# The short convolution of the SSD branch (phase `ab_xbc`): its taps divided between the Scalar and Vector engines, with a new handshake and the schedule around it

A Trainium2 kernel in raw Bass, reviewed for correctness before it was run.

## The reference

~~~python
import math
import jax, jax.numpy as jnp
from jax import lax
import numpy as np
D_MODEL = 1024
BATCH = 1
SEQ = 512
DEPTH = 2
DEC_BATCH = 1
DEC_SEQ = 32
PAST_LEN = 1024
CHUNK = 64
KEY_BLOCK = 16
N_AB = (DEPTH + 1) // 2
N_C = DEPTH // 2
D_A = D_MODEL
P_A = 64
H_A = D_A // P_A
N_A = 128
G_A = 2
CONV_K = 4
CONV_DIM_A = D_A + 2 * G_A * N_A
H_B = 4
DK_B = D_MODEL // 2 // H_B
DV_B = D_MODEL // H_B
GLA_LOWRANK = 16
GLA_GATE_NORM = 16.0
HGRN_EXPAND = 128
H_C = D_MODEL // HGRN_EXPAND
DK_C = HGRN_EXPAND
DV_C = D_MODEL // H_C
D_C = H_C * DK_C
D_FF = 2816
EPS = 1e-6
TINY = 1e-30
IN_AB = D_A + CONV_DIM_A + H_A + 2 * H_B * DK_B + 2 * H_B * DV_B + GLA_LOWRANK
IN_C = 2 * D_C + 2 * H_C * DV_C
F32 = jnp.float32
kernel_name = 'hybrid_ssd_gla_hgrn2_macaron_stream'
def pad_time(a, tp):
    return jnp.pad(a, [(0, 0), (0, tp - a.shape[1])] + [(0, 0)] * (a.ndim - 2))
def blocks(a, size):
    bsz, tp = a.shape[0], a.shape[1]
    return jnp.moveaxis(a.reshape((bsz, tp // size, size) + a.shape[2:]), 1, 0)
def unblocks(a):
    a = jnp.moveaxis(a, 0, 1)
    return a.reshape((a.shape[0], a.shape[1] * a.shape[2]) + a.shape[3:])
def split_cols(a, sizes):
    return jnp.split(a, np.cumsum(sizes)[:-1].tolist(), axis=-1)
def masked_decay(diff, mask):
    return jnp.where(mask, jnp.exp(jnp.where(mask, diff, 0.0)), 0.0)
def rms_norm(x, w):
    xf = x.astype(F32)
    y = xf * lax.rsqrt(jnp.mean(xf * xf, axis=-1, keepdims=True) + EPS)
    return (y * w.astype(F32)).astype(x.dtype)
def swiglu(x, w_gu, w_down):
    gate, up = jnp.split(x @ w_gu, 2, axis=-1)
    return (jax.nn.silu(gate) * up) @ w_down
def causal_dwconv(u, buf, w, b):
    ext = jnp.concatenate([buf.astype(u.dtype), u], axis=1)
    out = lax.conv_general_dilated(ext, w[:, None, :].astype(u.dtype), (1,), 'VALID',
                                   dimension_numbers=('NWC', 'WIO', 'NWC'),
                                   feature_group_count=u.shape[-1])
    return out + b, ext[:, -(CONV_K - 1):]
def ssd_scan(x, dt, a, bm, cm, h0):
    bsz, t, nh, hp = x.shape
    ng, ns = bm.shape[2], bm.shape[3]
    hpg = nh // ng
    tp = -(-t // CHUNK) * CHUNK
    xs = (blocks(pad_time(x, tp).reshape(bsz, tp, ng, hpg, hp), CHUNK),
          blocks(pad_time(dt, tp).reshape(bsz, tp, ng, hpg), CHUNK),
          blocks(pad_time(bm, tp), CHUNK),
          blocks(pad_time(cm, tp), CHUNK))
    a = a.reshape(ng, hpg)
    mask = jnp.tril(jnp.ones((CHUNK, CHUNK), dtype=bool))[None, :, :, None, None]
    def step(h, blk):
        xb, dtb, bb, cb = blk
        cum = jnp.cumsum(dtb * a, axis=1)
        decay = masked_decay(cum[:, :, None] - cum[:, None, :], mask)
        xdt = xb * dtb[..., None]
        cbs = jnp.einsum('bign,bjgn->bijg', cb, bb)
        y = jnp.einsum('bijg,bijgh,bjghp->bighp', cbs, decay, xdt)
        y = y + jnp.einsum('bign,bghpn,bigh->bighp', cb, h, jnp.exp(cum))
        h_new = (h * jnp.exp(cum[:, -1])[..., None, None]
                 + jnp.einsum('bjgn,bjgh,bjghp->bghpn', bb, jnp.exp(cum[:, -1:] - cum), xdt))
        return h_new, y
    h_t, ys = lax.scan(step, h0.reshape(bsz, ng, hpg, hp, ns), xs)
    return unblocks(ys).reshape(bsz, tp, nh, hp)[:, :t], h_t.reshape(bsz, nh, hp, ns)
def gated_la_scan(q, k, v, log_g, s0):
    t = q.shape[1]
    tp = -(-t // KEY_BLOCK) * KEY_BLOCK
    xs = tuple(blocks(pad_time(a, tp), KEY_BLOCK) for a in (q, k, v, log_g))
    mask = jnp.tril(jnp.ones((KEY_BLOCK, KEY_BLOCK), dtype=bool))[None, :, :, None, None]
    def step(s, blk):
        qb, kb, vb, gb = blk
        b = jnp.cumsum(gb, axis=1)
        decay = masked_decay(b[:, :, None] - b[:, None, :], mask)
        att = jnp.einsum('bihk,bijhk,bjhk->bijh', qb, decay, kb)
        o = (jnp.einsum('bijh,bjhv->bihv', att, vb)
             + jnp.einsum('bihk,bhkv->bihv', qb * jnp.exp(b), s))
        b_end = b[:, -1]
        s_new = (s * jnp.exp(b_end)[..., None]
                 + jnp.einsum('bjhk,bjhv->bhkv', kb * jnp.exp(b_end[:, None] - b), vb))
        return s_new, o
    s_t, outs = lax.scan(step, s0, xs)
    return unblocks(outs)[:, :t], s_t
def mixer_ab(u, ssm_h, conv_buf, gla_s, p, j):
    bsz, t, _ = u.shape
    z, xbc, dt, q, k, v, g, glr = split_cols(
        u @ p['ab_w_in'][j],
        [D_A, CONV_DIM_A, H_A, H_B * DK_B, H_B * DK_B, H_B * DV_B, H_B * DV_B, GLA_LOWRANK])
    xbc, conv_new = causal_dwconv(xbc, conv_buf, p['ssm_conv_w'][j], p['ssm_conv_b'][j])
    xbc = jax.nn.silu(xbc).astype(F32)
    xs, bm, cm = split_cols(xbc, [D_A, G_A * N_A, G_A * N_A])
    xs = xs.reshape(bsz, t, H_A, P_A)
    dt = jax.nn.softplus(dt.astype(F32) + p['ssm_dt_bias'][j])
    a = -jnp.exp(p['ssm_a_log'][j].astype(F32))
    y, ssm_new = ssd_scan(xs, dt, a, bm.reshape(bsz, t, G_A, N_A), cm.reshape(bsz, t, G_A, N_A),
                          ssm_h.astype(F32))
    y = (y + p['ssm_d'][j][:, None] * xs).reshape(bsz, t, D_A) * jax.nn.silu(z.astype(F32))
    y = rms_norm(y.reshape(bsz, t, G_A, D_A // G_A),
                 p['ssm_norm_w'][j].reshape(G_A, D_A // G_A)).reshape(bsz, t, D_A)
    q = q.astype(F32).reshape(bsz, t, H_B, DK_B) * DK_B ** -0.5
    k = k.astype(F32).reshape(bsz, t, H_B, DK_B)
    v = v.astype(F32).reshape(bsz, t, H_B, DV_B)
    gk = jax.nn.log_sigmoid((glr @ p['gla_w_gk'][j] + p['gla_b_gk'][j]).astype(F32)) / GLA_GATE_NORM
    o, gla_new = gated_la_scan(q, k, v, gk.reshape(bsz, t, H_B, DK_B), gla_s.astype(F32))
    o = rms_norm(o, p['gla_norm_w'][j]).reshape(bsz, t, H_B * DV_B) * jax.nn.silu(g.astype(F32))
    out = jnp.concatenate([y, o], axis=-1).astype(u.dtype) @ p['ab_w_out'][j]
    return out, ssm_new.astype(ssm_h.dtype), conv_new, gla_new.astype(gla_s.dtype)
def hgrn_lower_bounds(logits):
    s = jax.nn.softmax(logits.astype(F32), axis=0)
    return jnp.cumsum(s, axis=0) - s[0]
def mixer_c(u, s0, p, j, lb):
    bsz, t, _ = u.shape
    q, f, i, g = split_cols(u @ p['c_w_in'][j], [D_C, D_C, H_C * DV_C, H_C * DV_C])
    f = f.astype(F32)
    sig = jax.nn.sigmoid(f)
    forget = lb + (1.0 - lb) * sig
    log_f = jnp.log(jnp.maximum(forget, TINY))
    k = 1.0 - forget
    q = jax.nn.silu(q.astype(F32))
    o, s_new = gated_la_scan(q.reshape(bsz, t, H_C, DK_C), k.reshape(bsz, t, H_C, DK_C),
                             i.astype(F32).reshape(bsz, t, H_C, DV_C),
                             log_f.reshape(bsz, t, H_C, DK_C), s0.astype(F32))
    o = rms_norm(o, p['hgrn_norm_w'][j]).reshape(bsz, t, H_C * DV_C) * jax.nn.silu(g.astype(F32))
    return o.astype(u.dtype) @ p['c_w_out'][j], s_new.astype(s0.dtype)
def trunk(x, ssm0, conv0, gla0, hgrn0, p):
    lbs = hgrn_lower_bounds(p['hgrn_lb_logits'])
    new_ssm, new_conv, new_gla, new_hgrn = [], [], [], []
    h = x
    for l in range(DEPTH):
        h = h + 0.5 * swiglu(rms_norm(h, p['norm_ffn1'][l]), p['ffn1_w_gu'][l], p['ffn1_w_down'][l])
        u = rms_norm(h, p['norm_mix'][l])
        j = l // 2
        if l % 2 == 0:
            m, s_ssm, s_conv, s_gla = mixer_ab(u, ssm0[j], conv0[j], gla0[j], p, j)
            new_ssm.append(s_ssm)
            new_conv.append(s_conv)
            new_gla.append(s_gla)
        else:
            m, s_h = mixer_c(u, hgrn0[j], p, j, lbs[j])
            new_hgrn.append(s_h)
        h = h + m
        h = h + 0.5 * swiglu(rms_norm(h, p['norm_ffn2'][l]), p['ffn2_w_gu'][l], p['ffn2_w_down'][l])
    y = rms_norm(h, p['norm_final'])
    return y, jnp.stack(new_ssm), jnp.stack(new_conv), jnp.stack(new_gla), jnp.stack(new_hgrn)
def setup_inputs(seed: int = 0) -> dict:
    key = jax.random.key(seed)
    keys = list(jax.random.split(key, 40))
    def nrm(shape, scale):
        return scale * jax.random.normal(keys.pop(), shape, F32)
    def gain(shape):
        return 1.0 + 0.02 * jax.random.normal(keys.pop(), shape, F32)
    dt0 = jnp.exp(jax.random.uniform(keys.pop(), (N_AB, H_A), F32, math.log(1e-3), math.log(1e-1)))
    a_log = jnp.log(jax.random.uniform(keys.pop(), (N_AB, H_A), F32, 1.0, 16.0))
    w_out_ab = D_A + H_B * DV_B
    return {
        'x_prompt': nrm((BATCH, SEQ, D_MODEL), 1.0),
        'x_sample': nrm((DEC_BATCH, DEC_SEQ, D_MODEL), 1.0),
        'state_ssm': nrm((N_AB, DEC_BATCH, H_A, P_A, N_A), 0.05),
        'state_conv': nrm((N_AB, DEC_BATCH, CONV_K - 1, CONV_DIM_A), 1.0),
        'state_gla': nrm((N_AB, DEC_BATCH, H_B, DK_B, DV_B), 0.5),
        'state_hgrn': nrm((N_C, DEC_BATCH, H_C, DK_C, DV_C), 0.5),
        'norm_ffn1': gain((DEPTH, D_MODEL)),
        'ffn1_w_gu': nrm((DEPTH, D_MODEL, 2 * D_FF), D_MODEL ** -0.5),
        'ffn1_w_down': nrm((DEPTH, D_FF, D_MODEL), D_FF ** -0.5),
        'norm_mix': gain((DEPTH, D_MODEL)),
        'ab_w_in': nrm((N_AB, D_MODEL, IN_AB), D_MODEL ** -0.5),
        'ssm_conv_w': nrm((N_AB, CONV_K, CONV_DIM_A), CONV_K ** -0.5),
        'ssm_conv_b': nrm((N_AB, CONV_DIM_A), 0.02),
        'ssm_dt_bias': dt0 + jnp.log(-jnp.expm1(-dt0)),
        'ssm_a_log': a_log,
        'ssm_d': gain((N_AB, H_A)),
        'ssm_norm_w': gain((N_AB, D_A)),
        'gla_w_gk': nrm((N_AB, GLA_LOWRANK, H_B * DK_B), GLA_LOWRANK ** -0.5),
        'gla_b_gk': nrm((N_AB, H_B * DK_B), 0.02),
        'gla_norm_w': gain((N_AB, DV_B)),
        'ab_w_out': nrm((N_AB, w_out_ab, D_MODEL), w_out_ab ** -0.5),
        'c_w_in': nrm((N_C, D_MODEL, IN_C), D_MODEL ** -0.5),
        'hgrn_lb_logits': nrm((N_C, D_C), 1.0),
        'hgrn_norm_w': gain((N_C, DV_C)),
        'c_w_out': nrm((N_C, H_C * DV_C, D_MODEL), (H_C * DV_C) ** -0.5),
        'norm_ffn2': gain((DEPTH, D_MODEL)),
        'ffn2_w_gu': nrm((DEPTH, D_MODEL, 2 * D_FF), D_MODEL ** -0.5),
        'ffn2_w_down': nrm((DEPTH, D_FF, D_MODEL), D_FF ** -0.5),
        'norm_final': gain((D_MODEL,)),
    }
def reference(x_prompt, x_sample, state_ssm, state_conv, state_gla, state_hgrn,
              norm_ffn1, ffn1_w_gu, ffn1_w_down, norm_mix, ab_w_in, ssm_conv_w, ssm_conv_b,
              ssm_dt_bias, ssm_a_log, ssm_d, ssm_norm_w, gla_w_gk, gla_b_gk, gla_norm_w, ab_w_out,
              c_w_in, hgrn_lb_logits, hgrn_norm_w, c_w_out, norm_ffn2, ffn2_w_gu, ffn2_w_down,
              norm_final):
    p = dict(norm_ffn1=norm_ffn1, ffn1_w_gu=ffn1_w_gu, ffn1_w_down=ffn1_w_down, norm_mix=norm_mix,
             ab_w_in=ab_w_in, ssm_conv_w=ssm_conv_w, ssm_conv_b=ssm_conv_b, ssm_dt_bias=ssm_dt_bias,
             ssm_a_log=ssm_a_log, ssm_d=ssm_d, ssm_norm_w=ssm_norm_w, gla_w_gk=gla_w_gk,
             gla_b_gk=gla_b_gk, gla_norm_w=gla_norm_w, ab_w_out=ab_w_out, c_w_in=c_w_in,
             hgrn_lb_logits=hgrn_lb_logits, hgrn_norm_w=hgrn_norm_w, c_w_out=c_w_out,
             norm_ffn2=norm_ffn2, ffn2_w_gu=ffn2_w_gu, ffn2_w_down=ffn2_w_down, norm_final=norm_final)
    bp = x_prompt.shape[0]
    dtp = x_prompt.dtype
    y_prompt, ssm_p, conv_p, gla_p, hgrn_p = trunk(
        x_prompt,
        jnp.zeros((N_AB, bp, H_A, P_A, N_A), dtp),
        jnp.zeros((N_AB, bp, CONV_K - 1, CONV_DIM_A), dtp),
        jnp.zeros((N_AB, bp, H_B, DK_B, DV_B), dtp),
        jnp.zeros((N_C, bp, H_C, DK_C, DV_C), dtp),
        p)
    y_sample, ssm_s, conv_s, gla_s, hgrn_s = trunk(x_sample, state_ssm, state_conv, state_gla,
                                                   state_hgrn, p)
    return (y_prompt, y_sample, ssm_p, conv_p, gla_p, hgrn_p, ssm_s, conv_s, gla_s, hgrn_s)
_drawn_inputs = setup_inputs
def setup_inputs(seed=0):
    import zlib
    import numpy as np
    out = dict(_drawn_inputs(seed))
    spreads = {}
    factors = {'state_hgrn': 4.603,
     'norm_ffn1': 3.721,
     'ssm_d': 16.286,
     'ssm_norm_w': 15.265,
     'gla_b_gk': 6.607,
     'gla_norm_w': 22.645,
     'hgrn_norm_w': 54.072,
     'norm_ffn2': 6.143,
     'norm_final': 7.936}
    for name, (base, spread) in spreads.items():
        noise = np.random.default_rng([zlib.crc32(name.encode()), seed]).standard_normal(out[name].shape)
        drawn = base * np.exp(spread * noise) if base else spread * noise
        out[name] = __import__('jax').numpy.asarray(drawn.astype(out[name].dtype))
    for name, factor in factors.items():
        out[name] = (out[name] * factor).astype(out[name].dtype)
    return out
~~~

## The kernel before

This version passed the check below.

Parts that the change does not touch are left out, as marked.

~~~python
from contextlib import ExitStack
import concourse.bass as bass
from concourse import mybir
F = mybir.dt.float32
FR = mybir.dt.float32r
I32 = mybir.dt.int32
ALU = mybir.AluOpType
ACT = mybir.ActivationFunctionType
ds = bass.ds
P = 128
D = 1024
KT = D // P
TP, TS = 512, 32
T = TP + TS
HT = T // 2
CH = 128
NC = TP // CH
TPAD = TP + CH
FF = 2816
FT = FF // P
GROUPS = [(0, 12), (12, 10)]
NXT = 12
HA, PA = 16, 64
COL_Z, COL_XBC, COL_DT, COL_Q, COL_K, COL_V, COL_G, COL_LR = 0, 1024, 2560, 2576, 3088, 3600, 4624, 5648
EPS = 1e-6
TINY = 1e-30
CREDIT = 4
TREE = [64, 32, 16, 8, 4, 2, 1]
LV = len(TREE) + 1
V_F1, V_MIX, V_F2, V_FIN, V_CW, V_CB, V_SN = 0, 16, 32, 48, 56, 104, 116
V_GN, V_HN, V_BG, V_LB = 128, 130, 131, 135
NV = 143
NORM_COL = [V_F1, V_MIX, V_F2, V_F1 + 8, V_MIX + 8, V_F2 + 8, V_FIN]
FIRST = 3
# ... lines 35 to 57 left out
def build(nc, a, o):
    phases, unit_rows = dense_plan()
    plan = {name: (u, n, k) for name, u, n, k in phases}
    with ExitStack() as ctx:
        def sem(name):
            return ctx.enter_context(nc.semaphore(name))
# ... lines 64 to 73 left out
        H = place("H", [KT, T], w)
        XH = place("XH", [KT, T], w, FR)
        XL = place("XL", [KT, T], w, FR)
# ... lines 77 to 80 left out
        RS = place("RS", [T], w)
        LR = place("LR", [T], w)
        HSS = at("HSS", [D], w[0])
        SQ = place("SQ", [T], w)
        ACC = place("ACC", [T], w)
# ... lines 86 to 90 left out
        LB = place("LB", [4, KT], w)
        eps = place("eps", [1], w)
        TRI = place("TRI", [P], w)
        MASK = place("MASK", [5, P], w)
# ... lines 95 to 99 left out
        YF = place("YF", [KT, TPAD], w)
        yout = place("yout", [2, D], w)
        w = [free]
        AH = place("AH", [12, T], w, FR)
        AL = place("AL", [12, T], w, FR)
        TG = place("TG", [T], w)
        TU = place("TU", [T], w)
        AV = place("AV", [T], w)
        w = [free]
        DTG = place("DTG", [T], w)
        WGK = place("WGK", [512], w)
        keep_ab = w[0]
        XC = place("XC", [NXT, T], w)
        YH = at("YH", [KT, T], keep_ab, FR)
        keep_sz = w[0]
        SZ = place("SZ", [KT, T], w)
        YL = at("YL", [KT, T], keep_sz, FR)
        ssd0 = w[0]
        XE = [place(f"XE{b}", [T + 6], w) for b in range(2)]
        CV = [place(f"CV{b}", [T + 3], w) for b in range(2)]
        DTW = place("DTW", [8, T], w)
        XLAST = place("XLAST", [P], w)
# ... lines 122 to 124 left out
        DC = LR
        XCC = place("XCC", [NXT, CH], w)
        DCC = place("DCC", [CH], w)
        DCT = place("DCT", [P], w)
        CE = place("CE", [HA], w)
        EE = place("EE", [HA], w)
        DE = place("DE", [HA], w)
        HIO = at("HIO", [KT, P], w[0])
        XD = place("XD", [D], w)
        HSIO = at("HSIO", [KT, P], w[0])
        XDE = place("XDE", [D], w)
        BT = place("BT", [2 * P], w)
        CBM = place("CBM", [2, CH], w)
        LM = place("LM", [4, 4, CH], w)
        EP = place("EP", [KT, CH], w)
        Y = place("Y", [KT, CH], w)
        RY = place("RY", [2, CH], w)
        assert w[0] >= conv_end
        CLST = place("CLST", [P], w)
        HS = place("HS", [D], w)
        DCOL = place("DCOL", [KT], w)
        D16 = place("D16", [1], w)
        SEL = [at(f"SEL{q}", [4, P], raw_at[q] + 8 * P * 4) for q in range(4)]
        SELP = place("SELP", [KT, P], w)
# ... lines 149 to 151 left out
                st=[4, T], qw=[2, T], kw=[2, T], gw=[T], vw=[nv, TPAD], bw=[T], e1=[T], qe=[2, T], kd=[TPAD],
                xl=[LV - 1, T], vt=[NC + 1, nv * P], kt=[NC + 1, P], att=[NC, CH], s=[NC + 1, nv * P],
                et=[NC + 1], o=[nv, T]).items()}
            m["rh"] = LR
            m["si"] = at(tag + "si", [nv * P], raw_at[2] + 8 * P * 4)
            m["ats"] = at(tag + "ats", [TS], raw_at[3] + 8 * P * 4)
            if nv == 2:
                m["wg"], m["rm"], m["sq"] = SQ, ACC, place(tag + "sq", [nv, T], w)
            else:
                m["gn"], m["rm"] = SQ, place(tag + "rm", [T], w)
                m["gs"], m["sq"] = m["gw"], m["st"][:, 1:2, :]
            m["end"], m["nv"] = w[0], nv
            return m
        GM = scan_memory("g_", keep_ab, 2)
        w = [GM["end"]]
        ON = place("ON", [KT, T], w)
        w = [keep_ab]
        GOH = place("GOH", [KT, T], w, FR)
        GOL = place("GOL", [KT, T], w, FR)
        GG = place("GG", [T], w)
        GS = place("GS", [T], w)
        assert w[0] <= GM["end"]
        CM = scan_memory("c_", free, 1)
        w = [CM["end"]]
        COH = place("COH", [KT, T], w, FR)
        COL = place("COL", [KT, T], w, FR)
        PD = ctx.enter_context(nc.psum_tensor("PD", [P, 4, 512], F))
        PM = ctx.enter_context(nc.psum_tensor("PM", [P, 4, 512], F))
        def pair(b):
            return PD[:, 2 * (b % 2):2 * (b % 2) + 2, 0:HT]
        def two(x):
            return x.rearrange("p (s t) -> p s t", s=2)
        def tile(x, m):
            return x[:, ds(m, 1), :].rearrange("p a t -> p (a t)")
        names = """hi_ready lo_ready unit_done pair_read consts_made rows_landed vec_psum vec_ready x_psum h_ready
            xh_ready xl_ready sq_ready acc_done ms_ready rs_ready gate_scaled silu_done act_made ah_ready al_ready
            lowrank_landed lb_in lb_exp small_landed masks_made conv_ready xc_ready z_scaled sz_ready
            dt_abs dt_exp dt_plus dt_log last_rows last_psum last_copied last_stored d_psum selectors
            chunk_copied chunk_turned chunk_dct end_psum end_diff end_exp x_scaled cb_psum cb_masked
            cum_psum cum_diff decay_exp decay_made spread_psum spread_exp y_psum y_gated y_squared y_mean y_rstd
            y_weighted yh_ready yl_ready state_psum state_new h0_psum h0_landed h0_ready hout_psum hout_copied
            hout_stored scan_consts_made st_ready last_taken wg_copied gk_psum pre_act forget_made logs_made b_ready e1_ready
            kd_diff kd_exp kd_ready gk_read v_taken tree_diff tree_exp tree_made turned turned_read level_psum level_placed
            kv_psum s_ready o_psum o_copied o_mean o_rstd o_scaled oh_ready head_out s0_landed sp_stored ss_stored
            g_scaled gs_ready go_made goh_ready gol_ready y_ready yt_psum yt_copied yc_read""".split()
        S = {n: sem(n) for n in names}
        raw_landed = [sem(f"raw_landed{s}") for s in range(4)]
        x_landed = [sem(f"x_landed{s}") for s in range(2)]
        y_stored = [sem(f"y_stored{s}") for s in range(2)]
        passed = {e: sem(f"waits_passed_{e}") for e in ("sp", "act", "dve", "pe", "pool")}
        engines = {"sp": nc.sync, "act": nc.scalar, "dve": nc.vector, "pe": nc.tensor, "pool": nc.gpsimd}
        def hold(e, s, value):
            engines[e].wait_ge(s, value)
            if not isinstance(value, int):
                engines[e].sem_inc(passed[e], 1)
        def states_out(e):
            e.wait_ge(S["last_stored"], 32)
            e.wait_ge(S["hout_stored"], 64)
        def loop(e, lo, hi, body):
            if hi - lo >= 2:
                with engines[e].Fori(lo, hi) as i:
                    body(i)
            elif hi - lo == 1:
                body(lo)
        block = ctx.enter_context(nc.Block())
        @block.sync
        def _(sp):
            sp.wait_ge(S["consts_made"], 1)
            for col, name, pat, n in [
                    (V_F1, "norm_ffn1", "l (c p) -> (l c) p", 16), (V_MIX, "norm_mix", "l (c p) -> (l c) p", 16),
                    (V_F2, "norm_ffn2", "l (c p) -> (l c) p", 16), (V_FIN, "norm_final", "(c p) -> c p", 8),
                    (V_CW, "ssm_conv_w", "o k (c p) -> (o k c) p", 48), (V_CB, "ssm_conv_b", "o (c p) -> (o c) p", 12),
                    (V_SN, "ssm_norm_w", "o (c p) -> (o c) p", 8), (V_GN, "gla_norm_w", "o (c p) -> (o c) p", 2),
                    (V_HN, "hgrn_norm_w", "o (c p) -> (o c) p", 1), (V_BG, "gla_b_gk", "o (c p) -> (o c) p", 4),
# ... lines 226 to 232 left out
            def columns(name, view, start=0, end=None):
                u0, n, k = plan[name]
                def body(i):
                    for b in range(4):
# ... lines 237 to 239 left out
            def ffn(tag, gu, down):
                gu = gu.rearrange("(k p) n -> p k n", p=P)
                for g, (f0, nf) in enumerate(GROUPS):
                    columns(f"{tag}_up{g}", lambda b, i: gu[:, :, ds(i * (2 * P) + ((b % 2) * FF + (f0 + b // 2) * P), P)])
                    dn = down[f0 * P:(f0 + nf) * P, :].rearrange("(k p) n -> p k n", p=P)
                    columns(f"{tag}_down{g}", lambda b, i: dn[:, :, ds(i * (4 * P) + b * P, P)])
            def plain(w, col):
                return lambda b, i: w[:, :, ds(i * (4 * P) + (col + b * P), P)]
            win = a["ab_w_in"][0].rearrange("(k p) n -> p k n", p=P)
            wy = a["ab_w_out"][0][0:D, :].rearrange("(k p) n -> p k n", p=P)
# ... lines 250 to 252 left out
            ffn("l0f1", a["ffn1_w_gu"][0], a["ffn1_w_down"][0])
            u = plan["ab_small"][0]
            load(u, u % 4, win[:, :, COL_DT:COL_DT + HA], KT, HA, 0).then_inc(raw_landed[u % 4], 16)
            load(u, u % 4, win[:, :, COL_LR:COL_LR + 16], KT, 16, 32).then_inc(S["lowrank_landed"], 16)
            columns("ab_xbc", plain(win, COL_XBC), 0, 1)
            sp.wait_ge(S["h_ready"], 2 * KT)
            sp.dma_start(WGK[32:48, :], a["gla_w_gk"][0]).then_inc(S["small_landed"], 16)
            sp.dma_start(DTW[0:HA, 7, 0:1], a["ssm_dt_bias"].rearrange("o h -> h o")).then_inc(S["small_landed"], 16)
            sp.dma_start(DTW[0:HA, 7, 1:2], a["ssm_a_log"].rearrange("o h -> h o")).then_inc(S["small_landed"], 16)
            sp.dma_start(D16[32:48, 0:1], a["ssm_d"].rearrange("o h -> h o")).then_inc(S["small_landed"], 16)
            ssm = "o b (m e) p n -> (e p) (o b m) n"
            for e in range(2):
# ... lines 265 to 299 left out
        def _(pool):
# ... lines 301 to 314 left out
            for n, hf in enumerate(TREE[2:]):
# ... lines 316 to 322 left out
                pool.affine_select(out=right, in_=right, compare_op=ALU.is_ge, fill=0.0, base=hf - 1,
                                   pattern=[[2 * hf, nodes], [0, hf]], channel_multiplier=-1)
            pool.drain().then_inc(S["masks_made"], 1)
            def clear_selectors():
                pool.memset(SELP[:, :, :], 0.0)
# ... lines 328 to 339 left out
            def scan_consts(m):
# ... lines 341 to 347 left out
                pool.drain().then_inc(S["scan_consts_made"], 1)
            def lo(u, i, k):
                hold("pool", S["hi_ready"], u + 4 * i + 1)
                pool.tensor_tensor(wlo[u % 2][:, 0:k, :], raw[u % 4][:, 0:k, :],
                                   whi[u % 2][:, 0:k, :].bitcast(F), ALU.subtract).then_inc(S["lo_ready"], 1)
            MIXERS = (("ab_small", "ab_outo"), ("c_heads", "c_out"))
            def of_vector(u):
                return any(plan[f][0] + 2 <= u < plan[l][0] + plan[l][1] for f, l in MIXERS)
            for name, u0, n, k in phases:
# ... lines 357 to 381 left out
                def body(i):
                    for b in range(min(4, n)):
                        lo(u0 + b, i, k)
                loop("pool", first, max(n // 4, 1), body)
        @block.scalar
        def _(act):
            A = act.activation
            def logs_set():
                act.preload_act_table_set("natural_log_exp_and_others")
            def hi(ps, i, k):
                hold("act", raw_landed[ps % 4], 16 * i + 16 * (ps // 4 + 1))
                if ps == plan["ab_small"][0]:
                    act.wait_ge(S["lowrank_landed"], 16)
                hold("act", S["unit_done"], 4 * i + (ps - 1 + CREDIT))
                A(whi[ps % 2][:, 0:k, :], raw[ps % 4][:, 0:k, :], ACT.Copy).then_inc(S["hi_ready"], 1)
            def run(name, evac):
                u0, n, k = plan[name]
                steps = max(n // 4, 1)
                def body(i):
                    for b in range(min(4, n)):
                        hi(u0 + b + 2, i, k)
                        evac(i, b)
                loop("act", 0, steps - 1, body)
                i = steps - 1
                for b in range(min(4, n)):
                    ahead = u0 + 4 * i + b + 2
                    if ahead < len(unit_rows):
                        hi(ahead, 0, unit_rows[ahead])
                    evac(i, b)
            def x_out(e, m, final=False):
                hold("act", S["h_ready"], m + (e * KT + 1))
                if not final:
                    A(tile(XH, m), tile(H, m), ACT.Copy, scale=vec[:, ds(m + NORM_COL[e], 1)]).then_inc(S["xh_ready"], 1)
                hold("act", S["acc_done"], m + (9 * e + 1))
                A(SQ[:, :], tile(H, m), ACT.Square).then_inc(S["sq_ready"], 1)
            def rms(e):
                logs_set()
                act.wait_ge(S["ms_ready"], e + 1)
                A(two(LR[:, :]), PM[:, 0:2, 0:HT], ACT.Ln, scale=1.0 / D, bias=eps[:, 0:1])
                act.drain()
                A(RS[:, :], LR[:, :], ACT.Exp, scale=-0.5).then_inc(S["rs_ready"], 1)
            hidden = [0]
            def ffn(tag, e, final=False):
                for g, (f0, nf) in enumerate(GROUPS):
                    base = hidden[0]
                    def up(i, b):
                        if b % 2 == 0:
                            hold("act", S["gate_scaled"], 2 * i + (base + b // 2 + 1))
                            A(TG[:, :], TG[:, :], ACT.Silu).then_inc(S["silu_done"], 1)
                        else:
                            hold("act", S["act_made"], 2 * i + (base + b // 2 + 1))
                            A(tile(AH, 2 * i + b // 2), AV[:, :], ACT.Copy).then_inc(S["ah_ready"], 1)
                    run(f"{tag}_up{g}", up)
                    hidden[0] += nf
                    run(f"{tag}_down{g}", (lambda i, b: x_out(e, 4 * i + b, final)) if g else (lambda i, b: None))
                rms(e)
            act.sem_inc(S["xc_ready"], 2)
            act.wait_ge(S["vec_psum"], 1)
            A(vec[:, 0:P], PM[:, 2, 0:P], ACT.Copy)
            A(vec[:, P:NV], PM[:, 2, P:NV], ACT.Copy)
            A(cst[:, :], PM[:, 2, 2 * P:2 * P + 36], ACT.Copy)
            act.drain().then_inc(S["vec_ready"], 1)
            act.wait_ge(S["lb_in"], 1)
            A(LB[:, 1, :], LB[:, 0, :], ACT.Exp).then_inc(S["lb_exp"], 1)
            for u in range(2):
                act.wait_ge(raw_landed[u], 16)
                A(whi[u][:, 0:KT, :], raw[u][:, 0:KT, :], ACT.Copy).then_inc(S["hi_ready"], 1)
            for m in range(KT):
                x_out(0, m)
            rms(0)
            ffn("l0f1", 1)
            run("ab_small", lambda i, b: None)
            def xbc(i, b):
                hold("act", S["conv_ready"], 4 * i + (b + 1))
                A(XC[:, ds(4 * i + b, 1), 0:TP].rearrange("p a t -> p (a t)"), CV[b % 2][:, 0:TP], ACT.Silu)
                A(XC[:, ds(4 * i + b, 1), TP:T].rearrange("p a t -> p (a t)"), CV[b % 2][:, TP + 3:T + 3], ACT.Silu)
                act.drain().then_inc(S["xc_ready"], 1)
            run("ab_xbc", xbc)
            def dt_exps():
                act.wait_ge(S["dt_abs"], 1)
                A(DTW[0:HA, 2, :], DTW[0:HA, 1, :], ACT.Exp, scale=-1.0)
                A(DTW[0:HA, 7, 2:3], DTW[0:HA, 7, 1:2], ACT.Exp)
                act.drain().then_inc(S["dt_exp"], 1)
            def dt_log():
                act.wait_ge(S["dt_plus"], 1)
                A(DTW[0:HA, 4, :], DTW[0:HA, 3, :], ACT.Ln).then_inc(S["dt_log"], 1)
            def small_copies():
                act.wait_ge(S["last_psum"], 1)
                A(CLST[:, :], PM[:, 2, 0:P], ACT.Copy).then_inc(S["last_copied"], 1)
                act.wait_ge(S["d_psum"], 1)
                A(DCOL[:, :], PM[:, 3, 0:KT], ACT.Copy)
                act.wait_ge(S["h0_psum"], 1)
                for b in range(2):
                    A(HSS[:, 512 * b:512 * b + 512], PM[:, b, :], ACT.Copy)
                act.drain().then_inc(S["h0_ready"], 1)
            def z(i, b):
                hold("act", S["z_scaled"], 4 * i + (b + 1))
                A(tile(SZ, 4 * i + b), tile(SZ, 4 * i + b), ACT.Silu).then_inc(S["sz_ready"], 1)
                {1: dt_exps, 2: small_copies, 3: dt_log}.get(4 * i + b, lambda: None)()
            run("ab_z", z)
            def copy_chunk(c, t0, n=CH):
                act.drain()
                hold("act", S["state_new"], c + 1)
                A(XCC[:, :, 0:n], XC[:, :, ds(t0, n)], ACT.Copy)
                A(DCC[:, 0:n], DC[:, ds(t0, n)], ACT.Copy)
                act.drain().then_inc(S["chunk_copied"], 1)
            def chunk_exps(c):
                hold("act", S["end_diff"], c + 1)
                A(EE[:, :], EE[:, :], ACT.Exp)
                A(DE[:, :], DE[:, :], ACT.Exp)
                act.drain().then_inc(S["end_exp"], 1)
                for q in range(4):
                    hold("act", S["cum_diff"], 4 * c + (q + 1))
                    A(LM[:, q], LM[:, q], ACT.Exp).then_inc(S["decay_exp"], 1)
# ... lines 496 to 501 left out
            def chunk_norm(c, t0, n=CH):
                hold("act", S["y_mean"], c + 1)
                ry = RY[:, :, :].rearrange("p g t -> p (g t)")
                A(ry, PM[:, 3, 2 * CH:4 * CH], ACT.Ln, scale=2.0 / D, bias=eps[:, 0:1])
                act.drain()
                A(ry, ry, ACT.Exp, scale=-0.5).then_inc(S["y_rstd"], 1)
                hold("act", S["y_weighted"], c + 1)
                A(YH[:, :, ds(t0, n)], Y[:, :, 0:n], ACT.Copy).then_inc(S["yh_ready"], 1)
            def state_rows(k, dst):
                act.wait_ge(S["hout_psum"], k + 1)
                for b in range(2):
                    A(dst[:, 4 * b:4 * b + 4, :].rearrange("p m n -> p (m n)"), PM[:, 2 * k + b, :], ACT.Copy)
                act.drain().then_inc(S["hout_copied"], 1)
            act.sem_inc(S["y_rstd"], 1)
            copy_chunk(0, 0)
            with act.Fori(0, NC - 1) as c:
# ... lines 518 to 520 left out
            chunk_exps(NC - 1)
            copy_chunk(NC, TP, TS)
            chunk_norm(NC - 1, TP - CH)
            chunk_exps(NC)
            chunk_norm(NC, TP, TS)
            state_rows(0, HIO)
            run("ab_outy", lambda i, b: state_rows(1, HSIO) if 4 * i + b == 0 else None)
            def heads(name, nh, m, g0, scale, t0):
                u0 = plan[name][0]
                nv = m["nv"]
# ... lines 531 to 576 left out
                def decay(j):
                    act.wait_ge(S["b_ready"], j + g0 + 1)
                    A(m["e1"][:, :], m["bw"][:, :], ACT.Exp, scale=scale).then_inc(S["e1_ready"], 1)
                def end_decay(j):
                    act.wait_ge(S["kd_diff"], j + g0 + 1)
                    A(m["kd"][:, 0:T], m["kd"][:, 0:T], ACT.Exp, scale=scale).then_inc(S["kd_exp"], 1)
                def exps(j, lo, up):
                    for n in range(lo, up):
                        act.wait_ge(S["tree_diff"], (LV - 1) * (j + g0) + (n + 1))
                        t = TP if n < 2 else T
                        A(m["xl"][:, n, 0:t], m["xl"][:, n, 0:t], ACT.Exp, scale=scale).then_inc(S["tree_exp"], 1)
                def turned(j):
                    for v in range(nv + 1):
# ... lines 590 to 608 left out
                def rstd(j):
                    act.wait_ge(S["o_mean"], j + g0 + 1)
                    A(two(m["rh"][:, :]), PM[:, 2:4, 0:HT], ACT.Ln, scale=1.0 / (nv * P), bias=eps[:, 0:1])
                    act.drain()
                    A(m["rh"][:, :], m["rh"][:, :], ACT.Exp, scale=-0.5).then_inc(S["o_rstd"], 1)
                def out_hi(j):
                    if not gla:
# ... lines 616 to 672 left out
            def gate(i, b):
                hold("act", S["g_scaled"], 4 * i + (b + 1))
                A(GS[:, :], GG[:, :], ACT.Silu).then_inc(S["gs_ready"], 1)
                hold("act", S["go_made"], 4 * i + (b + 1))
                A(tile(GOH, 4 * i + b), GG[:, :], ACT.Copy).then_inc(S["goh_ready"], 1)
# ... lines 678 to 692 left out
        def _(dve):
            TT, STT, TSC = dve.tensor_tensor, dve.scalar_tensor_tensor, dve.tensor_scalar
            def lo(u):
                dve.wait_ge(S["hi_ready"], u + 1)
                TT(wlo[u % 2][:, 0:KT, :], raw[u % 4][:, 0:KT, :],
                   whi[u % 2][:, 0:KT, :].bitcast(F), ALU.subtract).then_inc(S["lo_ready"], 1)
            def run(name, evac):
                u0, n, _ = plan[name]
                def body(i):
# ... lines 702 to 704 left out
                loop("dve", 0, max(n // 2, 1), body)
            def run_low(name, evac, count):
                u0, n, _ = plan[name]
                for m in range(n):
# ... lines 709 to 720 left out
            def clear_acc():
                dve.memset(ACC[:, :], 0.0)
                dve.drain().then_inc(S["acc_done"], 1)
            def residual(e, scale, with_x, final=False):
                def evac(m, ps, b):
                    STT(two(tile(H, m)), pair(ps), scale, two(tile(H, m)), ALU.mult, ALU.add)
                    dve.drain().then_inc(S["pair_read"], 1)
# ... lines 728 to 732 left out
            def ffn(tag, e, final=False):
                dve.wait_ge(S["rs_ready"], e)
                for g, (f0, nf) in enumerate(GROUPS):
                    base = hidden[0]
                    def up(u, ps, b):
                        if b == 0:
                            TT(two(TG[:, :]), pair(ps), two(RS[:, :]), ALU.mult).then_inc(S["gate_scaled"], 1)
                            dve.drain().then_inc(S["pair_read"], 1)
                            return
                        TT(two(TU[:, :]), pair(ps), two(RS[:, :]), ALU.mult)
                        dve.drain().then_inc(S["pair_read"], 1)
                    u0, n, _ = plan[f"{tag}_up{g}"]
                    def body(i):
                        for b in range(2):
# ... lines 747 to 756 left out
                    if g:
                        clear_acc()
                    run(f"{tag}_down{g}", residual(e, 0.5, g == 1, final))
            dve.sem_inc(S["pair_read"], CREDIT)
            dve.wait_ge(S["vec_ready"], 1)
            TT(LB[:, 0, :], vec[:, V_LB:V_LB + KT], vec[:, V_LB:V_LB + KT], ALU.subtract).then_inc(S["lb_in"], 1)
            dve.wait_ge(S["lb_exp"], 1)
            dve.reciprocal(LB[:, 2, :], LB[:, 1, :])
            dve.drain()
            TT(LB[:, 1, :], LB[:, 1, :], LB[:, 2, :], ALU.mult)
            dve.drain()
            TT(LB[:, 2, :], LB[:, 1, :], LB[:, 1, :], ALU.subtract)
            dve.drain()
            TSC(LB[:, 3, :], LB[:, 2, :], -1.0, 1.0, ALU.mult, ALU.add)
            clear_acc()
            for m in range(KT):
                dve.wait_ge(S["x_psum"], m + 1)
                b = 2 * (m % 2)
                dve.tensor_copy(H[:, m, 0:TP], PM[:, b, :])
                dve.tensor_copy(H[:, m, TP:T], PM[:, b + 1, 0:TS])
                dve.drain().then_inc(S["h_ready"], 1)
                x_out(0, m)
            ffn("l0f1", 1)
            dve.memset(XLAST[:, :], 0.0)
            dve.memset(XE[0][:, 0:3], 0.0)
            dve.memset(XE[1][:, 0:3], 0.0)
            dve.wait_ge(S["masks_made"], 1)
            dve.wait_ge(S["rs_ready"], 2)
            def small(m, ps, b):
                TT(two(DTG[0:64, :]), pair(ps)[0:64], two(RS[0:64, :]), ALU.mult)
                dve.drain().then_inc(S["pair_read"], 1)
            dve.wait_ge(S["lo_ready"], plan["ab_small"][0] + 2 + CREDIT)
            run_low("ab_small", small, 1)
            def xbc(m, ps, b):
                e, cv, s0, s1 = XE[b], CV[b], PD[:, 2 * (ps % 2), :], PD[:, 2 * (ps % 2) + 1, :]
                TT(e[:, 3:3 + HT], s0[:, 0:HT], RS[:, 0:HT], ALU.mult)
                TT(e[:, 3 + HT:3 + TP], s1[:, 0:TP - HT], RS[:, HT:TP], ALU.mult)
                TT(e[:, TP + 6:T + 6], s1[:, TP - HT:HT], RS[:, TP:T], ALU.mult)
                dve.tensor_copy(e[:, TP + 3:TP + 6], cst[:, :].rearrange("p (r c) -> p c r", r=3)[:, ds(m, 1), :].rearrange("p a r -> p (a r)"))
                dve.drain().then_inc(S["pair_read"], 1)
                hold("dve", S["xc_ready"], m + 1)
                TSC(cv[:, :], e[:, 0:T + 3], vec[:, ds(m + V_CW, 1)], vec[:, ds(m + V_CB, 1)], ALU.mult, ALU.add)
                for k in range(1, 4):
                    dve.drain()
                    last = STT(cv[:, :], e[:, k:k + T + 3], vec[:, ds(m + (V_CW + NXT * k), 1)], cv[:, :], ALU.mult, ALU.add)
                last.then_inc(S["conv_ready"], 1)
                keep = XLAST[:, 0:6 * NXT].rearrange("p (r c) -> p c r", r=6)[:, ds(m, 1), :].rearrange("p a r -> p (a r)")
                dve.tensor_copy(keep[:, 0:3], e[:, TP:TP + 3])
                dve.tensor_copy(keep[:, 3:6], e[:, T + 3:T + 6])
                dve.drain()
            run_low("ab_xbc", xbc, NXT)
            dve.sem_inc(S["last_rows"], 1)
            def z(m, ps, b):
                TT(two(tile(SZ, m)), pair(ps), two(RS[:, :]), ALU.mult).then_inc(S["z_scaled"], 1)
                dve.drain().then_inc(S["pair_read"], 1)
            d = [DTW[0:HA, n, :] for n in range(7)]
            def dt_abs():
                dve.wait_ge(S["small_landed"], 64)
                TSC(d[0], DTG[0:HA, :], DTW[0:HA, 7, 0:1], None, ALU.add)
                dve.drain()
                STT(d[1], d[0], -1.0, d[0], ALU.mult, ALU.max).then_inc(S["dt_abs"], 1)
            def dt_plus():
                dve.wait_ge(S["dt_exp"], 1)
                TSC(d[3], d[2], 1.0, None, ALU.add).then_inc(S["dt_plus"], 1)
                dve.drain()
                TSC(d[5], d[3], -1.0, None, ALU.add)
                dve.drain()
                TSC(d[6], d[5], 0.0, None, ALU.is_equal)
                dve.drain()
                TT(d[5], d[5], d[6], ALU.add)
                dve.drain()
            def dt_divide():
                dve.reciprocal(d[5], d[5])
                dve.drain()
            def dt_softplus():
                dve.wait_ge(S["dt_log"], 1)
                TT(d[4], d[4], d[6], ALU.add)
                dve.drain()
                TT(d[4], d[4], d[2], ALU.mult)
                dve.drain()
                TT(d[4], d[4], d[5], ALU.mult)
                dve.drain()
                STT(d[4], d[0], 0.0, d[4], ALU.max, ALU.add)
                dve.drain()
            def dt_cumulated():
                TSC(d[5], d[4], DTW[0:HA, 7, 2:3], -1.0, ALU.mult, ALU.mult)
                dve.memset(d[6], 1.0)
                dve.drain()
                dve.memset(d[6][:, 0:T:CH], 0.0)
                dve.drain()
                dve.tensor_tensor_scan(d[3], d[6], d[5], 0.0, ALU.mult, ALU.add)
                dve.drain()
            def dt_place():
# ... lines 850 to 854 left out
            between = {0: dt_abs, 2: dt_plus, 3: dt_divide, 4: dt_softplus, 5: dt_cumulated, 6: dt_place}
            u0 = plan["ab_z"][0]
            for m in range(KT):
                dve.wait_ge(S["unit_done"], u0 + m + 1 + CREDIT)
                z(m, u0 + m, m)
                lo(u0 + m + 2)
                if m in between:
                    between[m]()
            dve.wait_ge(S["sz_ready"], KT)
            dve.wait_ge(S["h0_ready"], 1)
            dve.sem_inc(S["yl_ready"], 1)
            dve.sem_inc(S["state_new"], 1)
            def heads_over(x, n):
                return x.unsqueeze(2).broadcast_to([P, x.shape[1], n])
            def chunk_columns(c, n=CH):
                hold("dve", S["chunk_turned"], c + 1)
                dve.tensor_copy(DCT[:, :], PM[:, 2, 2 * P:3 * P])
                dve.tensor_copy(BT[:, :], PM[:, 2, 0:2 * P])
                TSC(CE[32:48, :], ident[32:48, 32:48], DCC[32:48, n - 1:n], None, ALU.mult)
                dve.drain().then_inc(S["chunk_dct"], 1)
            def chunk_body(c, t0, n=CH, before=None, state=HS):
# ... lines 876 to 892 left out
                for q in range(4):
                    hold("dve", S["cum_psum"], 4 * c + (q + 1))
                    TT(LM[:, q], PD[:, q, :].rearrange("p (h t) -> p h t", h=4), heads_over(DCT[:, 32 + 4 * q:36 + 4 * q], CH), ALU.subtract)
                    dve.drain()
                    TSC(LM[:, q], LM[:, q], 0.0, None, ALU.min).then_inc(S["cum_diff"], 1)
                for q in range(4):
                    hold("dve", S["decay_exp"], 4 * c + (q + 1))
# ... lines 900 to 924 left out
            def chunk_lo(c, t0, n=CH):
                hold("dve", S["yh_ready"], c + 1)
                TT(YL[:, :, ds(t0, n)], Y[:, :, 0:n], YH[:, :, ds(t0, n)].bitcast(F), ALU.subtract).then_inc(S["yl_ready"], 1)
            chunk_columns(0)
            chunk_body(0, 0)
# ... lines 930 to 939 left out
            def heads(name, nh, m, g0, weights, first):
# ... lines 941 to 969 left out
                def cumulate(j):
# ... lines 971 to 973 left out
                    dve.drain()
                    dve.tensor_tensor_scan(b_[:, :], m["rm"][:, :], m["gw"][:, :], 0.0, ALU.mult, ALU.add).then_inc(S["b_ready"], 1)
                    dve.drain()
                def end_diffs(j):
# ... lines 978 to 980 left out
                    dve.drain().then_inc(S["kd_diff"], 1)
                def diffs(lo, up):
                    for n in range(lo, up):
                        hf = TREE[n]
# ... lines 985 to 991 left out
                def decayed(j):
# ... lines 993 to 998 left out
                    dve.drain().then_inc(S["kd_ready"], 1)
                def products(j, lo, up):
                    for n in range(lo, up):
                        hf = TREE[n]
# ... lines 1003 to 1117 left out
            heads("ab_heads", 4, GM, 0, V_GN, 1)
            def gate(m, ps, b):
                TT(two(GG[:, :]), pair(ps), two(RS[:, :]), ALU.mult).then_inc(S["g_scaled"], 1)
                dve.drain().then_inc(S["pair_read"], 1)
                hold("dve", S["gs_ready"], m + 1)
# ... lines 1123 to 1143 left out
        def _(pe):
            mm = pe.matmul
            def unit(ps, i, k, rh, rl, before=None):
                hold("pe", S["lo_ready"], 2 * i + (ps + 1 + CREDIT))
                hold("pe", S["pair_read"], 2 * i + (ps - 1 + CREDIT))
# ... lines 1149 to 1155 left out
                last.then_inc(S["unit_done"], 1)
            def run(name, rh, rl, before=None, after_first=None):
                u0, n, k = plan[name]
                unit(u0, 0, k, rh, rl, before)
# ... lines 1160 to 1164 left out
            def run_rest(name, rh, rl):
                u0, n, k = plan[name]
                loop("pe", 1, n // 2, lambda i: (unit(u0, i, k, rh, rl), unit(u0 + 1, i, k, rh, rl)))
            def unit_rows(ps, r0, r1, k, rh, rl):
                if r0 == 0:
                    pe.wait_ge(S["lo_ready"], ps + 1 + CREDIT)
                    pe.wait_ge(S["pair_read"], ps - 1 + CREDIT)
                for r in range(r0, r1):
                    for p, (wt, x) in enumerate(((whi, rh), (whi, rl), (wlo, rh))):
# ... lines 1174 to 1222 left out
            def ssd_inputs():
                pe.wait_ge(S["last_rows"], 1)
                pe.transpose(PM[:, 2, 0:P], XLAST[:, :], ident[:, :]).then_inc(S["last_psum"], 1)
                pe.wait_ge(S["selectors"], 1)
                pe.wait_ge(S["small_landed"], 64)
                for m in range(KT):
                    last = mm(PM[:, 3, m:m + 1], SELP[32:48, m, :], D16[32:48, 0:1], start=True, stop=True)
# ... lines 1230 to 1234 left out
            def chunk(c, n, state=HS):
# ... lines 1236 to 1273 left out
                last.then_inc(S["y_mean"], 1)
            pe.wait_ge(S["pair_read"], plan["ab_outy"][0] + CREDIT)
            pe.wait_ge(S["h0_ready"], 1)
            with pe.Fori(0, NC) as c:
# ... lines 1278 to 1284 left out
            def heads(name, nh, m, g0, t0, ahead, before=None, after_first=None):
# ... lines 1286 to 1295 left out
                def turn(j):
                    if gla:
                        pe.wait_ge(S["gk_read"], min(j + 2, nh))
                    for v in range(nv + 1):
# ... lines 1300 to 1308 left out
                        for c in range(NC):
                            pe.transpose(PM[:, b, c * P:(c + 1) * P], src[:, c * CH:(c + 1) * CH], ident[:, :])
                        pe.transpose(PM[:, b + 1, 0:P], src[:, TP:TPAD], ident[:, :]).then_inc(S["turned"], 1)
                def tree(j):
                    g = j + g0
# ... lines 1314 to 1412 left out
INPUTS = ["x_prompt", "x_sample", "state_ssm", "state_conv", "state_gla", "state_hgrn", "norm_ffn1", "ffn1_w_gu",
# ... lines 1414 to 1416 left out
OUTPUTS = [("y_p", (1, 512, 1024)), ("y_s", (1, 32, 1024)),
           ("ssm_p", (1, 1, 16, 64, 128)), ("conv_p", (1, 1, 3, 1536)), ("gla_p", (1, 1, 4, 128, 256)), ("hgrn_p", (1, 1, 8, 128, 128)),
           ("ssm_s", (1, 1, 16, 64, 128)), ("conv_s", (1, 1, 3, 1536)), ("gla_s", (1, 1, 4, 128, 256)), ("hgrn_s", (1, 1, 8, 128, 128))]
def kernel(**inputs):
# ... lines 1421 to 1425 left out
    for name in INPUTS:
        x = np.ascontiguousarray(inputs[name])
        arrays["in_" + name] = x
        a[name] = nc.dram_tensor("in_" + name, x.shape, F, kind="ExternalInput").ap()
    for name, shape in OUTPUTS:
        o[name] = nc.dram_tensor("out_" + name, shape, F, kind="ExternalOutput").ap()
# ... lines 1432 to 1435 left out
~~~

## The change

The four-tap causal convolution ran wholly on the Vector engine, with the Scalar engine only applying Silu afterwards. The change gives the first tap and the bias to the Scalar engine as one Identity activation with per-partition scale and bias, so the Vector engine does three taps instead of four passes. `row_placed` tells the Scalar engine that a row is in `XE`, `first_tap` returns the started sum in `CV`, and `conv_ready` releases the Silu, which runs one row behind. The split of the weights for unit `ps + 2` moves ahead of the taps, so the Tensor engine gets its next weights sooner, and `xc_ready` disappears.

~~~diff
--- before.py
+++ after.py
@@ -184,9 +184,9 @@
         def tile(x, m):
             return x[:, ds(m, 1), :].rearrange("p a t -> p (a t)")
         names = """hi_ready lo_ready unit_done pair_read consts_made rows_landed vec_psum vec_ready x_psum h_ready
             xh_ready xl_ready sq_ready acc_done ms_ready rs_ready gate_scaled silu_done act_made ah_ready al_ready
-            lowrank_landed lb_in lb_exp small_landed masks_made conv_ready xc_ready z_scaled sz_ready
+            lowrank_landed lb_in lb_exp small_landed masks_made row_placed first_tap conv_ready z_scaled sz_ready
             dt_abs dt_exp dt_plus dt_log last_rows last_psum last_copied last_stored d_psum selectors
             chunk_copied chunk_turned chunk_dct end_psum end_diff end_exp x_scaled cb_psum cb_masked
             cum_psum cum_diff decay_exp decay_made spread_psum spread_exp y_psum y_gated y_squared y_mean y_rstd
             y_weighted yh_ready yl_ready state_psum state_new h0_psum h0_landed h0_ready hout_psum hout_copied
@@ -434,9 +434,8 @@
                     run(f"{tag}_up{g}", up)
                     hidden[0] += nf
                     run(f"{tag}_down{g}", (lambda i, b: x_out(e, 4 * i + b, final)) if g else (lambda i, b: None))
                 rms(e)
-            act.sem_inc(S["xc_ready"], 2)
             act.wait_ge(S["vec_psum"], 1)
             A(vec[:, 0:P], PM[:, 2, 0:P], ACT.Copy)
             A(vec[:, P:NV], PM[:, 2, P:NV], ACT.Copy)
             A(cst[:, :], PM[:, 2, 2 * P:2 * P + 36], ACT.Copy)
@@ -450,14 +449,24 @@
                 x_out(0, m)
             rms(0)
             ffn("l0f1", 1)
             run("ab_small", lambda i, b: None)
-            def xbc(i, b):
-                hold("act", S["conv_ready"], 4 * i + (b + 1))
-                A(XC[:, ds(4 * i + b, 1), 0:TP].rearrange("p a t -> p (a t)"), CV[b % 2][:, 0:TP], ACT.Silu)
-                A(XC[:, ds(4 * i + b, 1), TP:T].rearrange("p a t -> p (a t)"), CV[b % 2][:, TP + 3:T + 3], ACT.Silu)
-                act.drain().then_inc(S["xc_ready"], 1)
-            run("ab_xbc", xbc)
+            def first_tap(m):
+                act.wait_ge(S["row_placed"], m + 1)
+                act.drain()
+                A(CV[m % 2][:, :], XE[m % 2][:, 0:T + 3], ACT.Identity, scale=vec[:, V_CW + m:V_CW + m + 1],
+                  bias=vec[:, V_CB + m:V_CB + m + 1]).then_inc(S["first_tap"], 1)
+            def conv_silu(m):
+                act.wait_ge(S["conv_ready"], m + 1)
+                A(XC[:, m, 0:TP], CV[m % 2][:, 0:TP], ACT.Silu)
+                A(XC[:, m, TP:T], CV[m % 2][:, TP + 3:T + 3], ACT.Silu)
+            u0 = plan["ab_xbc"][0]
+            for m in range(NXT):
+                hi(u0 + m + 2, 0, KT)
+                first_tap(m)
+                if m:
+                    conv_silu(m - 1)
+            conv_silu(NXT - 1)
             def dt_exps():
                 act.wait_ge(S["dt_abs"], 1)
                 A(DTW[0:HA, 2, :], DTW[0:HA, 1, :], ACT.Exp, scale=-1.0)
                 A(DTW[0:HA, 7, 2:3], DTW[0:HA, 7, 1:2], ACT.Exp)
@@ -793,19 +802,22 @@
                 TT(e[:, 3 + HT:3 + TP], s1[:, 0:TP - HT], RS[:, HT:TP], ALU.mult)
                 TT(e[:, TP + 6:T + 6], s1[:, TP - HT:HT], RS[:, TP:T], ALU.mult)
                 dve.tensor_copy(e[:, TP + 3:TP + 6], cst[:, :].rearrange("p (r c) -> p c r", r=3)[:, ds(m, 1), :].rearrange("p a r -> p (a r)"))
                 dve.drain().then_inc(S["pair_read"], 1)
-                hold("dve", S["xc_ready"], m + 1)
-                TSC(cv[:, :], e[:, 0:T + 3], vec[:, ds(m + V_CW, 1)], vec[:, ds(m + V_CB, 1)], ALU.mult, ALU.add)
+                dve.sem_inc(S["row_placed"], 1)
+                if m < NXT:
+                    lo(ps + 2)
+                hold("dve", S["first_tap"], m + 1)
                 for k in range(1, 4):
-                    dve.drain()
                     last = STT(cv[:, :], e[:, k:k + T + 3], vec[:, ds(m + (V_CW + NXT * k), 1)], cv[:, :], ALU.mult, ALU.add)
+                    if k < 3:
+                        dve.drain()
                 last.then_inc(S["conv_ready"], 1)
                 keep = XLAST[:, 0:6 * NXT].rearrange("p (r c) -> p c r", r=6)[:, ds(m, 1), :].rearrange("p a r -> p (a r)")
                 dve.tensor_copy(keep[:, 0:3], e[:, TP:TP + 3])
                 dve.tensor_copy(keep[:, 3:6], e[:, T + 3:T + 6])
                 dve.drain()
-            run_low("ab_xbc", xbc, NXT)
+            run_low("ab_xbc", xbc, 0)
             dve.sem_inc(S["last_rows"], 1)
             def z(m, ps, b):
                 TT(two(tile(SZ, m)), pair(ps), two(RS[:, :]), ALU.mult).then_inc(S["z_scaled"], 1)
                 dve.drain().then_inc(S["pair_read"], 1)
~~~

## The check

The check is the build for the chip, then a run in the instruction-level simulator with its race detector on. The run must end, and the outputs must be finite and agree with the reference within bounds. The ways it can end:

A. it passes
B. a data race: two accesses to the same memory (SBUF, PSUM or DRAM) that nothing orders, a PSUM bank conflict among them
C. a semaphore race: a wait that different increments can meet, or an increment or clear that is not ordered with a wait and can change what the wait sees
D. deadlock or hang: instructions wait on each other for ever, whether the build finds the cycle, the simulator stops, or the run times out
E. NaN or inf turns up in an output or on the way
F. wrong values: finite, but they differ from the reference by more than the check allows
G. a read of memory that was never written or still holds another tile's data, or an access out of bounds
H. the build refuses the kernel: no space, an operand or instruction that the hardware rules do not allow, or a check of the builder such as low-precision accumulation
I. the chip stops the program with an error

## The review, before the run

**Cross-engine wait order.** This is the likeliest place for a deadlock. The Scalar engine's trip m is `hi(u0 + m + 2, 0, KT)`, `first_tap(m)`, `conv_silu(m - 1)`. The Vector engine's trip m waits for unit u0+m, evacuates it, raises `pair_read` and `row_placed`, runs `lo(ps + 2)`, waits `first_tap >= m + 1`, then does three taps and `conv_ready`.
- `lo(u0+m+2)` needs `hi_ready >= u0+m+3`. That `hi` precedes `first_tap(m)` and needs only the landed weights and unit u0+m, which the Vector engine has already seen done.
- `first_tap(m)` needs `row_placed >= m+1`, raised before `lo`.
- `conv_silu(m-1)` needs `conv_ready >= m`, from the Vector trip before. No cycle appears.
- PE unit u0+m needs `lo` and `pair_read` from trip m-2, so it stays one unit ahead.

**Counts.** `row_placed`, `first_tap` and `conv_ready` each get 12 increments from one engine, with waits of 1 to 12.
- The Scalar `hi` calls cover u0+2 to u0+13. `ab_small` ended at u0+1 and `ab_z` begins at u0+14, as before.
- With i=0 and the full unit number, the `raw_landed` and `unit_done` thresholds equal the old loop's values.
- The two `ab_z` units in this range have KT rows, matching the Vector `lo`.
- `run_low("ab_xbc", xbc, 0)` drops 12 calls to `lo` and `xbc` adds 12, provided the hidden body uses `count` as `m < count`. The `ab_z` loop has the same order, `lo` after the evacuation, but no `count`.

**XE.** The Vector engine writes columns 0:3 (memset), 3:515, 515:518 and 518:550. `dve.drain().then_inc(S["pair_read"], 1)` precedes `dve.sem_inc(S["row_placed"], 1)`. The parent already uses a drain followed by `sem_inc` to publish `XLAST` through `last_rows`. The Scalar engine reads 0:547, all written. Reuse at m+2 comes after the `first_tap` wait of trip m, and that increment fires on completion of the activation.

**CV.** `first_tap(m)` overwrites the buffer of row m-2. The Silu of m-2 was issued by the same engine in trip m-1, and `act.drain()` stands before the write. The Vector accesses for m-2 ended before `conv_ready` m-1, which that Silu waited for. This replaces the old `xc_ready` credit. The Vector taps wait for `first_tap`, and drains remain after k=1 and k=2. The removed drain before k=1 is covered by the semaphore for `cv` and by the evacuation drain for `e`.

**Overlaid memory.** CV lies over TG, TU and the start of AV of the FFN. The Scalar engine's first write follows `row_placed`, which follows a later PE unit and a Vector drain, so the earlier users are finished. XCC later covers XE and CV0. `copy_chunk` drains and waits on `state_new`, which the Vector engine raises long after row 11.

**XC.** Silu no longer drains, but the visible reader is `copy_chunk` on the same engine, which opens with `act.drain()`. Lines left out could hold another use of `xc_ready`; the name is gone, so that would be a build error. The parent needed it only for CV reuse.

**wlo, whi, raw.** `lo(ps+2)` overwrites the `wlo` half that unit ps read, after its `unit_done`. Moving it before the taps leaves that order intact.

**Numerics and operands.** Column `V_CW + m` is tap 0 and `V_CB + m` the bias. The Trainium skill's ScalarE page gives ACTIVATE as func(scale·in + bias) with per-partition operands, so Identity equals the old multiply-add to rounding. It also lists identity as filler in the table sets. `vec` was drained long before. Both engines pick the buffer by m % 2.

**Resources.** One semaphore more, about 128 in all, against the 256 on the core, of which some are reserved.

The least trusted place is the `row_placed` handshake with `lo(ps + 2)` between it and the `first_tap` wait, together with the hidden meaning of `count`.

A 0.89, B 0.04, C 0.01, D 0.02, E 0.003, F 0.015, G 0.005, H 0.015, I 0.002

Forecast: A.

## The result

The version passed the check. It also gave the right result on a Trainium2 chip.

## An earlier try

An earlier version of this change failed with a data race:

~~~text
RaceCondition: Single-core race (core 0)
WRITE(CV0_90) without proper synchronization with prior op READ(CV0_90) which is Activation instruction #152, but this WRITE is only synchronized with Activation instructions through #151.
Prior Instruction I-2215 : ACT Activation wait:S[conv_ready]>=1 out=[dt.float32@XC_84_set:[[6528, 128], [1, 512]]] in=[dt.float32@CV0_90_set:[[547, 128], [1, 512]], 0, 1, 0] func=ActivationFunctionType.Silu 
Current Instruction I-2221 : ACT Activation wait:S[row_placed]>=3 out=[dt.float32@CV0_90_set:[[547, 128], [1, 547]]] in=[dt.float32@XE0_88_set:[[550, 128], [1, 547]], dt.float32@vec_67_set+106:[[143, 128], [1, 1]], dt.float32@vec_67_set+58:[[143, 128], [1, 1]], 0] func=ActivationFunctionType.Identity  update:S[first_tap]++1
~~~

From that version to this one:

~~~diff
--- before.py
+++ after.py
@@ -446,18 +446,19 @@
                 act.wait_ge(raw_landed[u], 16)
                 A(whi[u][:, 0:KT, :], raw[u][:, 0:KT, :], ACT.Copy).then_inc(S["hi_ready"], 1)
             for m in range(KT):
                 x_out(0, m)
             rms(0)
             ffn("l0f1", 1)
             run("ab_small", lambda i, b: None)
             def first_tap(m):
                 act.wait_ge(S["row_placed"], m + 1)
+                act.drain()
                 A(CV[m % 2][:, :], XE[m % 2][:, 0:T + 3], ACT.Identity, scale=vec[:, V_CW + m:V_CW + m + 1],
                   bias=vec[:, V_CB + m:V_CB + m + 1]).then_inc(S["first_tap"], 1)
             def conv_silu(m):
                 act.wait_ge(S["conv_ready"], m + 1)
                 A(XC[:, m, 0:TP], CV[m % 2][:, 0:TP], ACT.Silu)
                 A(XC[:, m, TP:T], CV[m % 2][:, TP + 3:T + 3], ACT.Silu)
             u0 = plan["ab_xbc"][0]
             for m in range(NXT):
                 hi(u0 + m + 2, 0, KT)
~~~

## Why

**Reuse of `CV`, the place the earlier try decides.** In code order the Scalar engine issues `first_tap(1)`, the two Silu of row 0, `hi` of trip 2, then `first_tap(2)`. The last writes `CV[0]`, which the row-0 Silu read. The race message has exactly these two: a Silu with `conv_ready>=1` (row 0) and an Identity with `row_placed>=3` (row 2), both on `CV0_90`.

The semaphore that the write itself waits for, `row_placed`, comes from the Vector engine. `row_placed` 3 follows the Vector engine's wait for `first_tap` 2, which is raised by `first_tap(1)`. That is the activation issued directly before the first row-0 Silu, so it fits "only synchronized with Activation instructions through #151" against a reader numbered #152. Nothing passed through a semaphore says that the Silu is finished. Issue order on one engine did not satisfy the detector.

The present version differs from that try, in the diff printed, by one line in `first_tap`: `act.drain()` before the Identity. With it the check passes. The drain takes over what `act.drain().then_inc(S["xc_ready"], 1)` did in the parent, where the next writer of `CV` was the Vector engine.

**`XE` to the first tap.** The Vector engine writes the row, then runs `dve.drain().then_inc(S["pair_read"], 1)` and `dve.sem_inc(S["row_placed"], 1)`. The Scalar engine waits for `m + 1`. An increment ahead of that drain could release the tap on an unfinished row (not run). Row m+2 overwrites the buffer only after the wait for `first_tap` m+1 and the drain that closes `xbc`.

**`CV` from one engine to the other.** The Identity's own completion raises `first_tap`, and the Vector engine waits with `hold("dve", S["first_tap"], m + 1)`. That is why the drain before the tap k=1 could go: the semaphore covers `cv`, and the drain after the evacuation covers `e`. The taps k=2 and k=3 read `cv` as the tap before left it, and `if k < 3: dve.drain()` keeps a drain before each. The last tap raises `conv_ready`, which the Silu waits for.

**Progress.** In Scalar code order `hi(u0 + m + 2, 0, KT)` stands before `first_tap(m)` and `conv_silu(m - 1)`. In Vector code order the `row_placed` increment stands before `lo(ps + 2)`, and the taps after it. `hi` waits for `unit_done` of u0+m+1+CREDIT, that is for unit u0+m, and for its weights. So `lo` never waits on taps still ahead of it. Had `hi` come after a `conv_silu(m)` of the same trip, `lo` would have waited for `hi`, and that Silu for taps behind `lo`: a deadlock (not run).

**Counts.** Each of `row_placed`, `first_tap` and `conv_ready` gets 12 increments, and the waits run from 1 to 12. `lo` moves from `run_low` into `xbc` for all 12 rows.

**`XC`.** The Silu no longer drain after themselves. The reader in the printed lines, `copy_chunk`, is on the same engine and begins with `act.drain()`.

**Not settled.** One earlier try is shown. No run shown omits the other drains or one of the handshakes from this version, so their necessity rests on reading. The message names the first of the two Silu; the second reads the same buffer and the same drain covers it, but no message shows it racing.

## On a chip

The version also gave the right result on a Trainium2 chip, so what stays open is timing over other runs, not the values of that one. Whether the earlier try would have given wrong numbers on a chip is not shown. `row_placed` is raised by a separate `sem_inc` behind the drain, while the Trainium skill's page "PSUM — Partial Sum Buffer" advises putting the increment on the drain itself; the parent's `last_rows` has the same form.

## The review in hindsight

The forecast was right. The deciding step was in the paragraph on `CV`: "The Silu of m-2 was issued by the same engine in trip m-1, and `act.drain()` stands before the write." It looked for a completion between two activations of one engine rather than trusting their order, and the earlier try shows that this very line separates pass from race. It also saw that this drain replaces the `xc_ready` credit.

The deadlock reading held too: it placed `hi` before `first_tap` and `row_placed` before `lo` before concluding that there is no cycle.

The ranking of places was less good, though a data race, at 0.04, had the largest share among the failures. It called the `row_placed` handshake, with the hidden meaning of `count`, the least trusted place, yet the one failure shown, in an earlier try, was in the reuse of `CV`. The removed `xc_ready` credit pointed there: a credit that ordered reader before writer was deleted, and one drain was all that replaced it.

## What to carry to other kernels

When a write moves from one engine to another, list again every earlier reader of that buffer, those on the engine that now writes included. Deleting a credit semaphore removes an ordering edge, and the race detector did not accept issue order on one engine in its place; with a drain between the earlier reader and the write the check passed. Trace which instruction the incoming semaphore really follows; here it followed the activation just before the reader, one instruction too early.
